# A change to a kernel

A Trainium2 kernel in raw Bass. Each change is traced through the code before it is run; then its result is given, and at the end why.

## The inputs

From the reference program:

~~~python
D_MODEL = 1024
BATCH = 1
SEQ = 256
DEPTH = 1
HEAD_DIM = 64
ROPE_THETA = 10000.0
EPS = 1e-6
NEG_INF = -1e30
DIL_GROUPS = ((128, 1), (512, 4), (2048, 16))
N_DIL_GROUPS = 3
DIL_HEADS_PER_GROUP = 4
DIL_HEADS = N_DIL_GROUPS * DIL_HEADS_PER_GROUP
DIL_WIDTH = DIL_HEADS * HEAD_DIM
DIL_OUT = DIL_HEADS_PER_GROUP * HEAD_DIM
DIFF_HEADS = D_MODEL // (2 * HEAD_DIM)
DIFF_QK_WIDTH = DIFF_HEADS * 2 * HEAD_DIM
DIFF_V_WIDTH = DIFF_HEADS * 2 * HEAD_DIM
DIFF_Q_BLOCK = 128
N_BRANCHES = 2
GATE_WIDTH = N_BRANCHES * D_MODEL
IN_WIDTH = 3 * DIL_WIDTH + 2 * DIFF_QK_WIDTH + DIFF_V_WIDTH + GATE_WIDTH
IN_SPLITS = (DIL_WIDTH, 2 * DIL_WIDTH, 3 * DIL_WIDTH,
             3 * DIL_WIDTH + DIFF_QK_WIDTH,
             3 * DIL_WIDTH + 2 * DIFF_QK_WIDTH,
             3 * DIL_WIDTH + 2 * DIFF_QK_WIDTH + DIFF_V_WIDTH)
PEER_HEADS = 8
PEER_N_KEYS = 128
PEER_N_EXPERTS = PEER_N_KEYS * PEER_N_KEYS
PEER_TOPK = 16
PEER_QUERY_DIM = 256
PEER_CHUNK = 128
CHUNK = 64
def setup_inputs(seed=0):
    out = dict(first_inputs(seed))
    for name, value in second_inputs(seed + 1).items():
        if name != "x":
            out[name + "_2"] = value
    return out
def setup_inputs(seed=0):
    import zlib
    import numpy as np
    out = dict(_drawn_inputs(seed))
    spreads = {}
    factors = {'norm1_g': 4.375,
     'b_gate': 6.56,
     'qn_a': 7.009,
     'kn_a': 8.0,
     'qn_b': 7.135,
     'kn_b': 8.0,
     'lam_q1': 2.89,
     'lam_q2': 8.0,
     'lam_k2': 4.349,
     'subln_g': 4.967,
     'norm2_g': 2.798,
     'hgrn_norm_2': 3.943,
     'xattn_norm_2': 7.337,
     'mem_norm_2': 3.67,
     'b_group_2': 23.988,
     'b_expert_2': 45.721,
     'final_norm_2': 8.021,
     'ffn_norm_2': 7.932}
    for name, (base, spread) in spreads.items():
        noise = np.random.default_rng([zlib.crc32(name.encode()), seed]).standard_normal(out[name].shape)
        drawn = base * np.exp(spread * noise) if base else spread * noise
        out[name] = __import__('jax').numpy.asarray(drawn.astype(out[name].dtype))
    for name, factor in factors.items():
        out[name] = (out[name] * factor).astype(out[name].dtype)
    return out
~~~

## The kernel

This version passes the check below. Parts that the changes do not touch are left out, as marked.

~~~python
import concourse.bass as bass
from concourse import mybir
from contextlib import ExitStack
import math
P = 128
S = 256
TT = S // P
D = 1024
DC = D // P
HD = 64
A_SLOTS, A_GROUPS = 4, 3
A_HEADS = A_SLOTS * A_GROUPS
# ... lines 13 to 25 left out
N_KEYS, PH, TOPK = 128, 8, 16
# ... lines 27 to 30 left out
RH = 4
SEG = 64
LEVELS = 7
XH, XD = 4, 256
N_EXP, N_GRP, PER_GRP = 16, 4, 4
FE = 512
UW = 2048
NP = N_KEYS // 2
NB = NP // 2
NE = 8
GT = 8
GC = 32
ADA_GROUPS = 6 * D // UW
U_IN = ADA_GROUPS * DC
IN_BLOCKS = IN_W // 512
ADA_LATE = (ADA_GROUPS - 1) * DC
def in_at(k):
    return DC + k
U_PA = U_IN + 2 * IN_BLOCKS + 1
U_PB = U_PA + 1
U_WO = U_PB + 4
U_WQ = U_WO + 4
U_PEER = U_WQ + 8
U_MIX = U_PEER + 2 * NP
MIX_T = 5 * CW // 256
U_KV = U_MIX + MIX_T + 4
U_WO2 = U_KV + 8
U_XQ = U_WO2 + 4
# ... lines 59 to 64 stand in the diff
M_UNITS = 6 * STEPS
RAW_RING, W_RING = 6, 4
def m_in(s):
# ... lines 68 to 70 left out
T_H1, T_OA, T_OB, T_MIXED, T_H2, T_MIX, T_MEM, T_YB, T_HX, T_HF = range(10)
ROWS = {t: TT * (n + 1) for n, t in enumerate(t for t in range(10) if t != T_OA)}
T_GROUPS = [4, 1, 4, 4, 4, 4, 4, 2, 4, 4]
T_BASE = [sum(T_GROUPS[:k]) for k in range(11)]
def hybrid_block_then_mixer_memory_moe_kernel(nc, io):
# ... lines 76 to 79 left out
    with ctx:
        def sb(name, shape, dt=f32):
            return ctx.enter_context(nc.sbuf_tensor(name, shape, dt))
        def sem(name):
            return ctx.enter_context(nc.semaphore(name))
        raw = sb("raw", [P, 2, UW])
        whi = sb("whi", [P, 2, UW], f32r)
        wlo = sb("wlo", [P, 2, UW], f32r)
        X = sb("X", [P, TT, D])
        H = sb("H", [P, TT, D])
        thi = sb("thi", [P, DC, S], f32r)
# ... lines 91 to 96 stand in the diff
        iota = sb("iota", [P, S])
        SM = sb("SM", [P, 280])
        with nc.sbuf_tensor("BIG", [P, 16384], f32) as big_tensor:
            BIG = big_tensor
        whi_b = sb("whi_b", [P, 2, UW], f32r)
        wlo_b = sb("wlo_b", [P, 2, UW], f32r)
        ps = ctx.enter_context(nc.psum_tensor("ps", [P, 8, 512], f32))
# ... lines 104 to 109 left out
        cT, siluc = col(DC), col(DC)
# ... lines 111 to 172 left out
        routeT = MOD[:, 1024:1792].rearrange("p (q t) -> p q t", q=3)
        G = big.rearrange("p (j t) -> p j t", t=S)
        one_a = [mid[:, i * 1024:(i + 1) * 1024].rearrange("p (t n) -> p t n", t=GT) for i in range(2)]
        one_b = [mid[:, 2048 + i * 1024:3072 + i * 1024].rearrange("p (t n) -> p t n", t=GT) for i in range(2)]
        g_stage = [a.rearrange("p (j t) -> p j t", t=GC)
                   for a in (H[:, :, :].rearrange("p t n -> p (t n)"), MOD[:, 2048:4096])]
        g_spill = nc.dram_tensor("g_spill", (S // GC, P, N_KEYS // 2, GC), f32).ap()
# ... lines 180 to 185 stand in the diff
        hv = big[:, 5120:6144].rearrange("p (t n) -> p t n", t=TT)
        hg = big[:, 6144:7168].rearrange("p (t n) -> p t n", t=TT)
        conv_u = big[:, 7168:8192].rearrange("p (b t) -> p b t", b=4)
# ... lines 189 to 234 left out
        before = lup
# ... lines 236 to 244 left out
        raw_loaded = [sem("raw_loaded0"), sem("raw_loaded1")]
        unit_hi, unit_split, unit_used = sem("unit_hi"), sem("unit_split"), sem("unit_used")
# ... lines 247 to 257 left out
        rows_ready, tr_done, tr_hi, tr_lo = sem("rows_ready"), sem("tr_done"), sem("tr_hi"), sem("tr_lo")
# ... lines 259 to 269 left out
            sem("b_pv"), sem("b_out"))
        ob_sqd, ob_ms, ob_std = sem("ob_sqd"), sem("ob_ms"), sem("ob_std")
        gate_shift, gate_exp, routed, route_tr, route_in = (
# ... lines 273 to 278 stand in the diff
            sem("lev_full"), sem("lev_free"))
        conv_ready, conv_hi, conv_lo, ro_full, ro_copied, ro_sq, ro_ms, ro_std = (
            sem("conv_ready"), sem("conv_hi"), sem("conv_lo"), sem("ro_full"),
# ... lines 282 to 313 left out
        SPLIT_U = U_IN
# ... lines 315 to 317 left out
        def tr_place(t, k, first=0):
            if t == T_OA:
                return slice(0, 2), slice(0, S)
            per_tile = T_GROUPS[t] // TT
            tt, c = k // per_tile, first + 4 * (k % per_tile)
            return slice(c, c + 4), slice(tt * P, (tt + 1) * P)
        block = ctx.enter_context(nc.Block())
        @block.sync
        def _(sp):
# ... lines 327 to 342 stand in the diff
                if s == STEPS - PER_GRP:
                    sp.wait_ge(over_ready, 1)
                    over = sp.value_load(over_at[0:1, 0:1], min_val=0, max_val=6 * PER_GRP * (N_GRP - 1))
                def expert(e, k):
                    if e < N_EXP:
                        return stream[U_MOE + 6 * e + k, :, :]
                    at = over + (U_MOE + 6 * (e - N_EXP) + k)
                    return stream[bass.ds(at, 1), :, :].rearrange("a p n -> (a p) n")
# ... lines 351 to 357 left out
            for t in range(TT):
                sp.wait_ge(out_ready, t + 1)
                sp.dma_start(io["out"][t * P:(t + 1) * P, :], H[:, t, :]).then_inc(out_stored, 16)
            sp.wait_ge(out_stored, 16 * TT)
        @block.gpsimd
        def _(pool):
            nc.gpsimd.iota(iota[:, :], [[1, S]], base=0, channel_multiplier=0,
                           allow_small_or_imprecise_dtypes=True).then_inc(consts_ready, 1)
            nc.gpsimd.iota(pidx, [[0, 1]], base=0, channel_multiplier=1,
                           allow_small_or_imprecise_dtypes=True).then_inc(consts_ready, 1)
            nc.gpsimd.memset(ident[:, :], 0.0).then_inc(pool_chain, 1)
# ... lines 369 to 378 stand in the diff
            pool.wait_ge(unit_used, 2)
            pool.dma_start(b_gate, io["b_gate"].partition_broadcast(P)).then_inc(b_gate_loaded, 16)
# ... lines 381 to 387 left out
            pool.wait_ge(rope_done, TT)
            pool.wait_ge(rows_ready, ROWS[T_OB])
# ... lines 390 to 403 stand in the diff
                                   g_spill[:, :, bass.ds(2 * i + j, 1), :].rearrange("c p j t -> p (c j) t")
                                   ).then_inc(g_loaded, 16)
# ... lines 406 to 411 left out
            pool.wait_ge(rows_ready, ROWS[T_MIX])
            load_gain(3)
            pool.wait_ge(rows_ready, ROWS[T_MEM])
            load_gain(4)
            pool.wait_ge(rows_ready, ROWS[T_HX])
            load_gain(5)
            pool.dma_start(wr[:, :, :], io["router"].rearrange("p (c n) -> p c n", c=DC)).then_inc(router_loaded, 16)
            pool.dma_start(r_bias, io["router_b"].partition_broadcast(P)).then_inc(router_loaded, 16)
            pool.wait_ge(rows_ready, ROWS[T_HF])
            load_gain(6)
        @block.scalar
        def _(act):
# ... lines 424 to 429 left out
            def hi(u, off=0, at=None, at_off=None):
                s = u - SPLIT_U
                at, at_off = (u, off) if at is None else (at, at_off)
                act.wait_ge(raw_loaded[u % 2], 16 * (at // 2 + 1) + 8 * at_off)
                if s >= 2:
                    act.wait_ge(unit_used, s - 1 + off)
                nc.scalar.activation(whi[:, u % 2, :], raw[:, u % 2, :], ACT.Copy).then_inc(unit_hi, 1)
            def used(u, off=0):
                act.wait_ge(unit_used, u - SPLIT_U + 1 + off)
# ... lines 439 to 451 left out
            def tr_high(t, first=0):
                for k in range(T_GROUPS[t]):
# ... lines 454 to 456 left out
                    nc.scalar.activation(thi[:, chunks, tokens], ps[:, 4 + g % 2, :].rearrange(
                        "p (c t) -> p c t", t=tokens.stop - tokens.start), ACT.Copy).then_inc(tr_hi, 1)
# ... lines 459 to 523 left out
            for g in range(0, NQK // 4 * TT, 2):
                act.wait_ge(qkT_done, g + 1)
                t, b4 = g % TT, g // TT
                nc.scalar.activation(qkT[:, 4 * b4:4 * b4 + 4, t * P:(t + 1) * P],
                                     ps[:, 4 + g % 4, :].rearrange("p (b t) -> p b t", b=4), ACT.Copy).then_inc(qkT_even, 1)
# ... lines 529 to 539 left out
            def b_copy(h):
                act.wait_ge(b_tr, h + 1)
                nc.scalar.activation(b_pT[h % 2], ps[:, 4 + h % 2, :], ACT.Copy).then_inc(b_trT, 1)
# ... lines 543 to 559 left out
            hi(U_PA + 1)
# ... lines 561 to 565 left out
            hi(U_PA + 2)
            tr_high(T_OB)
            for u in range(U_PB, U_WO):
                hi(u + 2)
            tr_high(T_MIXED)
            for u in range(U_WO, U_WQ):
                hi(u + 2)
            norm(1, X, x_ready, (1, 2))
            tr_high(T_H2)
            def head_scores(h):
                act.wait_ge(keys_scored, h + 1)
                nc.scalar.activation(mid[:, 0:TT * 2048].rearrange("p (t n) -> p t n", t=TT)[:, :, 256 * h:256 * (h + 1)],
# ... lines 578 to 584 stand in the diff
            head_scores(PH - 1)
            def kept_exp(t):
# ... lines 587 to 648 stand in the diff
            nc.scalar.activation(lb, lb, ACT.Exp).then_inc(lb_exp, 1)
            norm(3, mem, mem_loaded, (16, 16))
            for u in range(MIX_T):
                hi(U_MIX + u + 2)
                evac(N_MT + u, U_MIX + u, mixT[:, 2 * u:2 * u + 2, :].rearrange("p b t -> p (b t)"))
# ... lines 654 to 656 left out
            hi(U_MIX + MIX_T + 2)
            act.wait_ge(f_ready, 1)
            nc.scalar.activation(dec, sig, ACT.Ln).then_inc(f_log, 1)
            hi(U_MIX + MIX_T + 3)
            for t in range(TT):
                evac(N_MV + t, U_MIX + MIX_T + 1, hv[:, t, :])
            hi(U_KV)
            hi(U_KV + 1)
            for t in range(TT):
                evac(N_MV + 2 + t, U_MIX + MIX_T + 3, hg[:, t, :], ACT.Silu)
            act.wait_ge(conv_ready, 1)
            nc.scalar.activation(conv_phi, conv_y, ACT.Copy).then_inc(conv_hi, 1)
# ... lines 669 to 686 left out
            for t in range(TT):
                act.wait_ge(ro_full, t + 1)
                nc.scalar.activation(ro[:, t, :], ps[:, 4 + t, :], ACT.Copy).then_inc(ro_copied, 1)
# ... lines 690 to 706 left out
            def x_out(h):
                act.wait_ge(xo_full, h + 1)
                nc.scalar.activation(thi[:, 2 * h:2 * h + 2, :].rearrange("p c t -> p (c t)"),
                                     ps[:, 6 + h % 2, :], ACT.Copy).then_inc(xo_hi, 1)
            x_exp(0)
            for i in range(XH * TT):
# ... lines 713 to 716 left out
                nc.scalar.activation(x_pT[h % 2][:, :, t * P:(t + 1) * P],
                                     ps[:, 4 + i % 2, 0:S].rearrange("p (k t) -> p k t", k=TT),
                                     ACT.Copy).then_inc(x_trT, 1)
# ... lines 720 to 724 left out
            def m_high(m):
# ... lines 726 to 728 left out
                else:
                    act.wait_ge(unit_used, U_XO + (2 if m < 2 else 4) - SPLIT_U)
                nc.scalar.activation(m_whi[m % W_RING], m_raw[m % RAW_RING], ACT.Copy).then_inc(m_hi, 1)
# ... lines 732 to 734 left out
            for k in (0, 2):
                act.wait_ge(hf_tr, k + 1)
                nc.scalar.activation(hT[:, 4 * (k % 2):4 * (k % 2) + 4, k // 2 * P:(k // 2 + 1) * P],
                                     ps[:, 4 + k, :].rearrange("p (c t) -> p c t", c=4), ACT.Copy).then_inc(hf_even, 1)
# ... lines 739 to 742 left out
            def gathered_high(b):
                for q in range(2):
                    act.wait_ge(rows_moved, 2 * b + q + 1)
                    nc.scalar.activation(thi[:, 4 * q:4 * q + 4, b % 2 * P:(b % 2 + 1) * P],
                                         ps[:, 5 + q, :].rearrange("p (c t) -> p c t", c=4), ACT.Copy).then_inc(rows_hi, 1)
            def hidden_high(s):
                act.wait_ge(hid_tr, s + 1)
                nc.scalar.activation(phi[:, s % 2, :], ps[:, 2, :], ACT.Copy).then_inc(hid_hi, 1)
            def rows_out(b):
                act.wait_ge(m_used, m_down(PER_GRP * (b + 1) - 1) + 2)
                for h in range(2):
                    nc.scalar.activation(y_rows[:, h * 512:(h + 1) * 512], ps[:, 3 + h, :], ACT.Copy).then_inc(y_copied, 1)
# ... lines 755 to 779 left out
        def _(dve):
            chain = [0]
            def mark(ins):
                chain[0] += 1
                ins.then_inc(dve_chain, 1)
# ... lines 785 to 792 stand in the diff
                dve.wait_ge(unit_used, u - SPLIT_U + 1 + off)
            def tr_low(t, first=0):
                for k in range(T_GROUPS[t]):
                    g = T_BASE[t] + k
                    chunks, tokens = tr_place(t, k, first)
                    dve.wait_ge(tr_hi, g + 1)
                    nc.vector.tensor_tensor(tlo[:, chunks, tokens], ps[:, 4 + g % 2, :].rearrange(
                        "p (c t) -> p c t", t=tokens.stop - tokens.start), thi[:, chunks, tokens].bitcast(f32),
                        ALU.subtract).then_inc(tr_lo, 1)
# ... lines 802 to 827 left out
            def root_mean(stat, width, ready, ms, rooted, count):
                dve.wait_ge(*ready)
                nc.vector.tensor_scalar(stat, stat, 1.0 / width, EPS, ALU.mult, ALU.add).then_inc(ms, 1)
                dve.wait_ge(rooted, count)
# ... lines 832 to 837 left out
            def ada_sum(u):
                g, c = u // DC, u % DC
                at = u if g == 0 else U_PA - ADA_LATE + u - DC
                dve.wait_ge(raw_loaded[at % 2], 16 * (at // 2 + 1))
                if c:
                    dve.wait_ge(unit_split, at)
# ... lines 844 to 848 left out
                last.then_inc(unit_split, 1)
            def ada_rows(g):
                dve.wait_ge(ada_full, g + 1)
                for m in range(4):
                    row = 4 * g + m
                    plus = 1.0 if row // 2 in (1, 4) else 0.0
                    got, out = ps[:, ada_bank(g) + m, :], MOD[:, row * 512:(row + 1) * 512]
# ... lines 856 to 880 left out
            dve.wait_ge(rows_ready, ROWS[T_H1])
# ... lines 882 to 1058 left out
            for t in range(TT):
                rows = obv[:, t * B_HEADS:(t + 1) * B_HEADS, :]
                nc.vector.tensor_tensor(rows, rows, subln.unsqueeze(1).broadcast_to([P, B_HEADS, P]),
                                        ALU.mult).then_inc(rows_ready, 1)
            def group(n, u, t, h, mul, out, first, last_sem, total=None):
                used(u)
                cols = slice(h * 512, (h + 1) * 512)
# ... lines 1066 to 1122 left out
            for t in range(TT):
# ... lines 1124 to 1161 left out
                for s in range(2):
                    pick = score[s].rearrange("p (k j) -> p k j", j=TOPK)
                    mark(nc.vector.tensor_tensor(pick, half_f[s].unsqueeze(2).broadcast_to([P, PH * TOPK, TOPK]),
                                                 iota[:, 0:TOPK].unsqueeze(1).broadcast_to([P, PH * TOPK, TOPK]),
                                                 ALU.is_equal))
                    settle()
                    pick4 = score[s].rearrange("p (h k j) -> p h k j", h=PH, k=TOPK)
                    mark(nc.vector.tensor_tensor(pick4, pick4,
                                                 top_f[:, :, s, :].unsqueeze(2).broadcast_to([P, PH, TOPK, TOPK]),
# ... lines 1171 to 1175 left out
                nc.vector.tensor_tensor(gate_e, best_v, best_v[:, :, 0:1].broadcast_to([P, PH, TOPK]),
                                        ALU.subtract).then_inc(gate_shift, 1)
# ... lines 1178 to 1180 left out
                mark(nc.vector.reciprocal(gate_r, gate_s))
                settle()
                nc.vector.tensor_tensor(route[:, t, 2, :].rearrange("p (h k) -> p h k", h=PH), gate_e,
# ... lines 1184 to 1205 stand in the diff
                gelu, out = buffers or (act_s[i % 2], act_w[i % 2])
                dve.wait_ge(gelu_done, i + 1 + off)
                nc.vector.tensor_tensor(out.rearrange("p (j t) -> p j t", j=2), gelu.rearrange("p (j t) -> p j t", j=2),
                                        G[:, bass.ds(place + 2 * off, 2), :], ALU.mult).then_inc(w_done, 1)
# ... lines 1210 to 1237 stand in the diff
                mark(nc.vector.tensor_tensor(mid[:, n * 512:(n + 1) * 512], ps[:, n, :], g2[:, cols], ALU.mult))
                if n % 2:
                    t = n // 2
# ... lines 1241 to 1243 left out
            lo(U_MIX + 1)
            dve.wait_ge(x_ready, 2 * TT)
            norm(2, X, rows_ready)
            tr_low(T_MIX)
            mark(nc.vector.tensor_copy(lint, iota[:, 0:P]))
            mark(nc.vector.tensor_scalar(lup, iota[:, 0:P], pidx, None, ALU.is_gt))
# ... lines 1250 to 1261 left out
            nc.vector.tensor_tensor(lb, lb2[:, RH:2 * RH], lb2[:, 0:RH], ALU.subtract).then_inc(lb_diff, 1)
# ... lines 1263 to 1342 left out
            def collect(l):
                dve.wait_ge(lev_full, l + 1)
                bank = 4 + 2 * (l % 2)
# ... lines 1346 to 1352 left out
                for t in range(TT):
                    got = ps[:, bank + t, :].rearrange("p (h n) -> p h n", h=RH)
# ... lines 1355 to 1363 left out
            for l in range(1, LEVELS + 2):
# ... lines 1365 to 1368 left out
                if l == 1:
                    dve.wait_ge(conv_hi, 1)
                    nc.vector.tensor_tensor(conv_plo, conv_y, conv_phi.bitcast(f32), ALU.subtract).then_inc(conv_lo, 1)
# ... lines 1372 to 1384 left out
            for t in range(TT):
                nc.vector.tensor_tensor(H[:, t, 0:CW], ro[:, t, :], hg[:, t, :], ALU.mult).then_inc(rows_ready, 1)
            tr_low(T_YB, 4)
            def residual(n0, u0, ahead):
                for b in range(2):
                    if 2 * b < ahead:
                        lo(u0 + 2 * b + 2)
                    for t in range(TT):
                        n = n0 + 2 * b + t
                        used(u0 + 2 * b + 1)
                        cols = slice(b * 512, (b + 1) * 512)
# ... lines 1396 to 1411 left out
            def x_low(h):
                dve.wait_ge(xo_hi, h + 1)
                nc.vector.tensor_tensor(tlo[:, 2 * h:2 * h + 2, :],
                                        ps[:, 6 + h % 2, :].rearrange("p (c t) -> p c t", c=2),
                                        thi[:, 2 * h:2 * h + 2, :].bitcast(f32), ALU.subtract).then_inc(xo_lo, 1)
# ... lines 1417 to 1429 left out
            def m_low(m):
                dve.wait_ge(m_hi, m + 1)
                nc.vector.tensor_tensor(m_wlo[m % W_RING], m_raw[m % RAW_RING], m_whi[m % W_RING].bitcast(f32),
                                        ALU.subtract).then_inc(m_lo, 1)
# ... lines 1434 to 1456 left out
            nc.vector.tensor_tensor(lv, lv, r_sum.unsqueeze(2).broadcast_to([P, TT * NG5, 4]),
                                    ALU.subtract).then_inc(r_ready, 1)
# ... lines 1459 to 1486 left out
            count = ps[:, 7, TT * N_GRP:(TT + 1) * N_GRP]
# ... lines 1488 to 1499 left out
            def slots_of(b):
                for t in range(TT):
                    nc.vector.tensor_scalar(to_slot[:, b, t, :], iota[:, 0:P], dest[:, t:t + 1], -float(SLOTS * b),
                                            ALU.subtract, ALU.is_equal).then_inc(slots_ready, 1)
# ... lines 1504 to 1521 left out
            def gathered_low(b):
                for q in range(2):
                    dve.wait_ge(rows_hi, 2 * b + q + 1)
                    at = slice(b % 2 * P, (b % 2 + 1) * P)
                    nc.vector.tensor_tensor(tlo[:, 4 * q:4 * q + 4, at], ps[:, 5 + q, :].rearrange("p (c t) -> p c t", c=4),
                                            thi[:, 4 * q:4 * q + 4, at].bitcast(f32), ALU.subtract).then_inc(rows_lo, 1)
# ... lines 1528 to 1537 left out
            def hidden_low(s):
                dve.wait_ge(hid_hi, s + 1)
                nc.vector.tensor_tensor(plo[:, s % 2, :], ps[:, 2, :], phi[:, s % 2, :].bitcast(f32),
                                        ALU.subtract).then_inc(hid_lo, 1)
            def add_rows(b, t):
                for h in range(2):
                    cols = slice(h * 512, (h + 1) * 512)
                    dve.wait_ge(y_back, 4 * b + 2 * t + h + 1)
                    nc.vector.tensor_tensor(X[:, t, cols], X[:, t, cols], ps[:, 5 + h, :], ALU.add).then_inc(y_added, 1)
# ... lines 1547 to 1589 left out
        def _(pe):
            def mm3(out, ahi, alo, bhi, blo, start, stop):
                nc.tensor.matmul(out, ahi, bhi, start=start, stop=False)
# ... lines 1593 to 1599 stand in the diff
            def transposes(t, src):
                if t == T_OA:
                    pe.wait_ge(a_out, A_SLOTS * TT)
                for k in range(T_GROUPS[t]):
                    g = T_BASE[t] + k
                    chunks, tokens = tr_place(t, k)
                    if t != T_OA:
                        pe.wait_ge(rows_ready, ROWS[t] - TT + tokens.start // P + 1)
                    if g >= 2:
                        pe.wait_ge(tr_lo, g - 1)
# ... lines 1610 to 1615 left out
            def split_rows(t):
                pe.wait_ge(tr_lo, T_BASE[t + 1])
            def rows_of(c, rows):
                return thi[:, c, rows], tlo[:, c, rows]
            def block_rows(n, u, off=0, uoff=0, at=None, units=(0, 1), source=rows_of):
# ... lines 1621 to 1623 left out
                for k in units:
                    arrived((u if at is None else at) + k, uoff)
                    s = (u + k) % 2
                    for t in range(TT):
                        for c in range(4):
                            rows = slice(t * P, (t + 1) * P)
                            cols = slice(c * 512, (c + 1) * 512)
                            ahi, alo = source(4 * k + c, rows)
                            last = mm3(ps[:, (n + t) % 4, :], ahi, alo, whi[:, s, cols], wlo[:, s, cols],
                                       k == 0 and c == 0, k == 1 and c == 3)
                    last.then_inc(unit_used, 1)
            def block_T(out, u, uoff=0):
                arrived(u, uoff)
                s = u % 2
                for fb in range(2):
                    for c in range(DC):
                        cols = slice(c * 256 + fb * P, c * 256 + (fb + 1) * P)
                        last = mm3(out[:, fb * S:(fb + 1) * S], whi[:, s, cols], wlo[:, s, cols],
                                   thi[:, c, :], tlo[:, c, :], c == 0, c == DC - 1)
# ... lines 1643 to 1649 stand in the diff
                    last = nc.tensor.matmul(ps[:, ada_bank(g) + m, :], ones, ada_acc[g][:, m * 512:(m + 1) * 512],
                                            start=True, stop=True)
                last.then_inc(ada_full, 1)
            pe.wait_ge(ones_ready, 1)
            ada_sums(0, DC)
# ... lines 1655 to 1659 left out
            with pe.Fori(0, (IN_BLOCKS - 2) // 2) as i:
# ... lines 1661 to 1664 left out
            for t in range(TT):
                n = N_PA - 2 + t
                free_bank(n)
                for c in range(DC):
                    rows = slice(t * P, (t + 1) * P)
                    cols = slice(c * 256, (c + 1) * 256)
                    last = mm3(ps[:, n % 4, 0:256], thi[:, c, rows], tlo[:, c, rows], whi[:, u % 2, cols],
                               wlo[:, u % 2, cols], c == 0, c == DC - 1)
            last.then_inc(unit_used, 1)
# ... lines 1674 to 1782 left out
            for n in range(4):
                t, h = n // 2, n % 2
                free_bank(N_PA + n)
                for c in range(2):
                    cols = slice(c * D + h * 512, c * D + (h + 1) * 512)
# ... lines 1788 to 1790 left out
            last.then_inc(unit_used, 1)
# ... lines 1792 to 1799 left out
            transposes(T_H2, H)
            split_rows(T_H2)
            def head_scores(h):
# ... lines 1803 to 1806 left out
                for t in range(TT):
                    for k in range(2):
                        last = nc.tensor.matmul(ps[:, n_scores(h) % 4, (2 * t + k) * P:(2 * t + k + 1) * P],
                                                qT[:, 2 * h + k, t * P:(t + 1) * P], keysT[:, 2 * h + k, :],
# ... lines 1811 to 1816 stand in the diff
            head_scores(PH - 1)
            u0 = U_PEER
            def scores_of(i, u, off=0, uoff=0):
                if i >= 2:
# ... lines 1821 to 1827 stand in the diff
                if q == 2:
                    pe.wait_ge(route_in, 1)
                for t in range(TT):
# ... lines 1831 to 1850 stand in the diff
                pe.wait_ge(w_lo, i + 1 + off)
                for j in range(2):
                    for t in range(TT):
                        for h in range(2):
                            rows = slice(j * S + t * P, j * S + (t + 1) * P)
                            cols = slice(j * D + h * 512, j * D + (h + 1) * 512)
                            last = mm3(ps[:, 2 * t + h, :], phi[:, i % 2, rows], plo[:, i % 2, rows],
# ... lines 1858 to 1874 stand in the diff
                group_T(N_MT + u, U_MIX + u)
            for b in range(2):
                block_rows(N_MV + 2 * b, U_MIX + MIX_T + 2 * b)
# ... lines 1878 to 1901 left out
            for t in range(TT):
                for h in range(RH):
                    cols = slice(h * P, (h + 1) * P)
# ... lines 1905 to 1929 left out
            def x_values(h):
# ... lines 1931 to 1933 left out
                for c in range(2):
                    for k in range(TT):
                        cols = slice(h * XD + c * P, h * XD + (c + 1) * P)
# ... lines 1937 to 1958 left out
            for k in range(4):
                t = k // 2
                pe.wait_ge(rows_ready, ROWS[T_HF] - TT + t + 1)
# ... lines 1962 to 2005 left out
            def gate_up(s, bank):
# ... lines 2007 to 2011 left out
                for c in range(DC):
                    cols = slice(c * 256, (c + 1) * 256)
# ... lines 2014 to 2023 left out
            def down(s):
# ... lines 2025 to 2028 left out
                for k in range(2):
                    u = m_down(s) + k
                    pe.wait_ge(m_lo, u + 1)
                    for c in range(2):
                        rows = slice((2 * k + c) * P, (2 * k + c + 1) * P)
                        for h in range(2):
                            cols = slice(c * D + h * 512, c * D + (h + 1) * 512)
# ... lines 2036 to 2069 left out
def _stream(i):
# ... lines 2071 to 2074 left out
    def cols(w):
# ... lines 2076 to 2132 left out
~~~

## The check

Each version is built for the chip and then run in the instruction-level simulator with its race detector on. The run must end, and the outputs must be finite and agree with the reference within bounds. A version can fail by a data race, a semaphore race, a deadlock, NaN or inf, wrong values, a read of memory that it has not written, or a refusal by the build. The simulator fills memory that was never written with NaN and refuses most reads of bytes that still belong to an earlier tile. The race detector takes semaphore waits and drains, with what follows from them, as order. Queue order serves between TensorE's matmuls and transposes, except in the row-tile case below; on another engine it does not order a compute instruction's write after an earlier compute instruction's read, whatever the distance. It also counts as data races, when nothing orders them, two engines on one PSUM bank and 32-partition quadrant, reads included; two matmuls from different row tiles of one tiling mode into one bank and quadrant; and two Pool instructions in which different Q7 cores both read or both write the same 16 partitions, the cores being counted from each operand's start partition. A wait on an engine's compute instruction covers its earlier compute instructions. Most reads of SBUF or PSUM bytes last written under another tensor's name are refused, padding included.

## Change 1, to the kernel above

~~~diff
--- before.py
+++ after.py
@@ -59,6 +59,19 @@
 U_XO = U_XQ + 4
 U_MOE = U_XO + 4
 NU = U_MOE + 6 * N_EXP
+EARLY, KEPT = 16, 6
+WHOLE_0, WHOLE_1 = U_WQ + 2, U_PEER + EARLY
+WHOLE = WHOLE_1 - WHOLE_0
+def at_u(i):
+    return U_PEER + i if i < EARLY else U_PEER + 2 * EARLY + max(0, 2 * (i - EARLY) - 1)
+def at_v(i):
+    return U_PEER + EARLY + i if i < EARLY else min(U_PEER + 2 * EARLY + 2 + 2 * (i - EARLY), U_MIX - 1)
+def u_from(i):
+    return U_PEER + i if i < NE else U_PEER + 2 * NE + max(0, 2 * (i - NE) - 1)
+def v_from(i):
+    return U_PEER + NE + i if i < NE else min(U_PEER + 2 * NE + 2 + 2 * (i - NE), U_MIX - 1)
+def splits(u):
+    return u if u < WHOLE_1 else u - WHOLE
 SLOTS = P
 N_BLK = N_GRP + 1
 STEPS = N_BLK * PER_GRP
@@ -91,6 +104,8 @@
         tlo = sb("tlo", [P, DC, S], f32r)
         MOD = sb("MOD", [P, 6 * D])
         MID = sb("MID", [P, 7168])
+        with nc.sbuf_tensor("h2T", [P, DC, S], f32) as h2T_tensor:
+            h2T = h2T_tensor
         phi = sb("phi", [P, 2, 512], f32r)
         plo = sb("plo", [P, 2, 512], f32r)
         ident = sb("ident", [P, P])
@@ -180,6 +195,11 @@
         act_s = [mid[:, 4096 + i * 512:4608 + i * 512] for i in range(2)]
         act_w = [mid[:, 5120 + i * 512:5632 + i * 512] for i in range(2)]
         early = act_w + act_s + [a[:, i * 512:(i + 1) * 512] for a in (gain, MOD[:, 4096:5120]) for i in range(2)]
+        s_spill = nc.dram_tensor("s_spill", (EARLY - KEPT, P, 512), f32).ap()
+        def early_in(i):
+            return early[i] if i < KEPT else early[KEPT + i % 2]
+        def early_out(i):
+            return early[i] if i < KEPT else early[4 + (i + 2 - KEPT) % 4]
         mixT = big[:, 0:20 * S].rearrange("p (b t) -> p b t", b=20)
         conv_phi, conv_plo = (a[:, :, :].rearrange("p j (c t) -> p (j c) t", t=S) for a in (phi, plo))
         cb, cc, cx, hq, hz = (mixT[:, 4 * k:4 * k + 4, :] for k in range(5))
@@ -273,6 +293,7 @@
             sem("gate_shift"), sem("gate_exp"), sem("routed"), sem("route_tr"), sem("route_in"))
         oa_ready, ob_ready, g_full, g_free = sem("oa_ready"), sem("ob_ready"), sem("g_full"), sem("g_free")
         g_spilled, g_loaded = [sem("g_spilled0"), sem("g_spilled1")], sem("g_loaded")
+        h2_joined, s_spilled, s_loaded = sem("h2_joined"), [sem("s_spilled0"), sem("s_spilled1")], sem("s_loaded")
         gelu_done, w_done, w_hi, w_lo = sem("gelu_done"), sem("w_done"), sem("w_hi"), sem("w_lo")
         lb_diff, lb_exp, z_sig, f_ready, f_log, lev_d, lev_exp, lev_qk, lev_full, lev_free = (
             sem("lb_diff"), sem("lb_exp"), sem("z_sig"), sem("f_ready"), sem("f_log"), sem("lev_d"), sem("lev_exp"), sem("lev_qk"),
@@ -327,16 +348,27 @@
             stream = io["stream"]
             for k in range(2):
                 sp.dma_start(raw[:, k, :], stream[k, :, :]).then_inc(raw_loaded[k], 16)
-            with sp.Fori(1, U_MOE // 2) as i:
-                for k in range(2):
-                    sp.wait_ge(unit_split, 2 * i + (k - 1))
-                    sp.dma_start(raw[:, k, :], stream[bass.ds(2 * i + k, 1), :, :].rearrange("a p n -> (a p) n")
-                                 ).then_inc(raw_loaded[k], 16)
+            def stream_units(first, last, whole):
+                with sp.Fori(first // 2, last // 2) as i:
+                    for k in range(2):
+                        sp.wait_ge(unit_split, 2 * i + (k - 1 - whole))
+                        sp.dma_start(raw[:, k, :], stream[bass.ds(2 * i + k, 1), :, :].rearrange("a p n -> (a p) n")
+                                     ).then_inc(raw_loaded[k], 16)
+            stream_units(2, WHOLE_0 + 2, 0)
+            apart = {at_u(i): u_from(i) for i in range(NP)} | {at_v(i): v_from(i) for i in range(NP)}
+            resume = U_PEER + 2 * EARLY + 2
+            for u in range(WHOLE_0 + 2, resume):
+                if u - 2 < WHOLE_1:
+                    sp.wait_ge(unit_used, u - 2 - SPLIT_U + 1)
+                else:
+                    sp.wait_ge(unit_split, splits(u - 2) + 1)
+                sp.dma_start(raw[:, u % 2, :], stream[apart.get(u, u), :, :]).then_inc(raw_loaded[u % 2], 16)
+            stream_units(resume, U_MOE, WHOLE)
             def load(m, unit):
                 if m >= RAW_RING:
                     sp.wait_ge(m_lo, m - RAW_RING + 1)
                 elif m >= 4:
-                    sp.wait_ge(unit_split, U_MOE + m - 5)
+                    sp.wait_ge(unit_split, splits(U_MOE) + m - 5)
                 sp.dma_start(m_raw[m % RAW_RING], unit).then_inc(m_loaded[m % RAW_RING], 16)
             sp.wait_ge(rows_ready, ROWS[T_YB])
             for s in range(STEPS):
@@ -369,10 +401,6 @@
             pool.wait_ge(pool_chain, 1)
             nc.gpsimd.affine_select(out=ident[:, :], in_=ident[:, :], compare_op=ALU.not_equal, fill=1.0, base=0,
                                     pattern=[[-1, P]], channel_multiplier=1).then_inc(consts_ready, 1)
-            def lo(u):
-                pool.wait_ge(unit_hi, u - SPLIT_U + 1)
-                nc.gpsimd.tensor_tensor(wlo[:, u % 2, :], raw[:, u % 2, :], whi[:, u % 2, :].bitcast(f32),
-                                        ALU.subtract).then_inc(unit_split, 1)
             def load_gain(j):
                 pool.dma_start(gain, io["gains"][j, :].partition_broadcast(P)).then_inc(gain_loaded, 16)
             load_gain(0)
@@ -390,14 +418,23 @@
             load_gain(1)
             pool.wait_ge(rows_ready, ROWS[T_MIXED])
             pool.dma_start(keysT, io["keysT"].rearrange("p (b n) -> p b n", b=NHH)).then_inc(keys_loaded, 16)
-            pool.wait_ge(rows_ready, ROWS[T_H2])
-            for u in range(U_WQ + 2, U_PEER + NE + 2):
-                if u == U_WQ + 2:
-                    pool.wait_ge(unit_split, u)
-                lo(u)
+            pool.wait_ge(tr_lo, T_BASE[T_H2 + 1])
+            nc.gpsimd.tensor_tensor(h2T[:, :, :], thi[:, :, :].bitcast(f32), tlo[:, :, :].bitcast(f32), ALU.add
+                                    ).then_inc(h2_joined, 1)
             for b in range(2):
                 pool.wait_ge(g_spilled[b], 16 * (S // GC // 2))
-            with pool.Fori(0, NB) as i:
+            for b in range(2):
+                pool.wait_ge(s_spilled[b], 16 * ((EARLY - KEPT) // 2))
+            for i in range(EARLY):
+                if i + 4 >= KEPT and i + 4 < EARLY:
+                    if i + 4 >= KEPT + 2:
+                        pool.wait_ge(w_lo, i + 1)
+                    pool.dma_start(early_out(i + 4), s_spill[i + 4 - KEPT, :, :]).then_inc(s_loaded, 16)
+                pool.wait_ge(w_done, i + 1)
+                for j in range(2):
+                    pool.dma_start(G[:, 2 * i + j:2 * i + j + 1, :].rearrange("p j (c t) -> p (j c) t", t=GC),
+                                   g_spill[:, :, 2 * i + j, :].rearrange("c p t -> p c t")).then_inc(g_loaded, 16)
+            with pool.Fori(EARLY, NB) as i:
                 pool.wait_ge(w_done, i + 1)
                 for j in range(2):
                     pool.dma_start(G[:, bass.ds(2 * i + j, 1), :].rearrange("p j (c t) -> p (j c) t", t=GC),
@@ -578,7 +615,6 @@
                                      ps[:, n_scores(h) % 4, :].rearrange("p (t n) -> p t n", t=TT), ACT.Copy
                                      ).then_inc(acc_free, 1)
             for h in range(PH):
-                hi(U_WQ + h + 2)
                 evac(n_query(h), U_WQ + h, qT[:, 2 * h:2 * h + 2, :].rearrange("p b t -> p (b t)"))
                 if h:
                     head_scores(h - 1)
@@ -587,62 +623,68 @@
                 act.wait_ge(gate_shift, t + 1)
                 nc.scalar.activation(gate_e, gate_e, ACT.Exp).then_inc(gate_exp, 1)
             u0 = U_PEER
+            def early_act(i):
+                used(at_u(i))
+                if i >= KEPT + 2:
+                    act.wait_ge(s_spilled[i % 2], 16 * ((i - KEPT) // 2))
+                bank = 4 + i % 2 if i < NE else i % 2
+                nc.scalar.activation(early_in(i), ps[:, bank, :], ACT.Gelu).then_inc(gelu_done, 1)
+                if i >= KEPT:
+                    act.wait_ge(gelu_done, i + 1)
+                    act.dma_start(s_spill[i - KEPT, :, :], early_in(i)).then_inc(s_spilled[i % 2], 16)
             for i in range(NE):
-                hi(u0 + i + 2)
-                used(u0 + i)
-                nc.scalar.activation(early[i], ps[:, 4 + i % 2, :], ACT.Gelu).then_inc(gelu_done, 1)
+                early_act(i)
                 if i == NE // 2:
                     kept_exp(0)
             kept_exp(1)
             for q in range(3):
                 act.wait_ge(route_tr, q + 1)
                 nc.scalar.activation(routeT[:, q, :], ps[:, 4 + q % 2, 0:S], ACT.Copy).then_inc(route_in, 1)
-            def gates_out(i, first):
-                per = GC // GT
-                for b in range(2):
-                    for k in range(per):
-                        n = b * per + k
-                        act.wait_ge(g_full, 2 * per * i + (n + 1))
-                        got = (ps[:, 4 + 2 * (n % 2):6 + 2 * (n % 2), :].rearrange("p a n -> p (a n)")
-                               .rearrange("p (t j) -> p j t", j=N_KEYS))
-                        nc.scalar.activation(G[:, :, bass.ds(2 * GC * i + n * GT, GT)], got[:, 0:2 * NB, :],
-                                             ACT.Copy).then_inc(g_free, 1)
-                        if k == 0 and not first:
-                            act.wait_ge(g_spilled[b], 16 * i)
-                        nc.scalar.activation(g_stage[b][:, :, k * GT:(k + 1) * GT], got[:, 2 * NB:, :],
-                                             ACT.Copy).then_inc(g_free, 1)
-                    act.wait_ge(g_free, 4 * per * i + 2 * per * (b + 1))
-                    act.dma_start(g_spill[bass.ds(2 * i + b, 1), :, :, :].rearrange("c p j t -> (c p) j t"),
-                                  g_stage[b]).then_inc(g_spilled[b], 16)
-            gates_out(0, True)
-            with act.Fori(1, S // (2 * GC)) as i:
-                gates_out(i, False)
+            for n in range(S // GT):
+                c, k = n // (GC // GT), n % (GC // GT)
+                act.wait_ge(g_full, n + 1)
+                got = (ps[:, 4 + 2 * (n % 2):6 + 2 * (n % 2), :].rearrange("p a n -> p (a n)")
+                       .rearrange("p (t j) -> p j t", j=N_KEYS))
+                nc.scalar.activation(G[:, :, n * GT:(n + 1) * GT], got[:, 0:2 * NB, :], ACT.Copy).then_inc(g_free, 1)
+                if k == 0 and c >= 2:
+                    act.wait_ge(g_spilled[c % 2], 16 * (c // 2))
+                nc.scalar.activation(g_stage[c % 2][:, :, k * GT:(k + 1) * GT], got[:, 2 * NB:, :],
+                                     ACT.Copy).then_inc(g_free, 1)
+                if k == GC // GT - 1:
+                    act.wait_ge(g_free, 2 * (n + 1))
+                    act.dma_start(g_spill[c:c + 1, :, :, :].rearrange("c p j t -> (c p) j t"),
+                                  g_stage[c % 2]).then_inc(g_spilled[c % 2], 16)
+                if k == 0 and c:
+                    early_act(NE + c - 1)
+                if n == S // GT - 2:
+                    hi(at_v(0))
+            early_act(EARLY - 1)
+            hi(at_v(1))
             def gated_high(i, off=0, source=None):
                 act.wait_ge(w_done, i + 1 + off)
                 nc.scalar.activation(phi[:, i % 2, :], act_w[i % 2] if source is None else source, ACT.Copy
                                      ).then_inc(w_hi, 1)
             def expert_act(i, off=0):
-                used(u1 if i == NE else u1 + 2 * (i - NE) - 1, 2 * off)
+                used(at_u(i), 2 * off)
                 nc.scalar.activation(act_s[i % 2], ps[:, 4 + i % 2, :], ACT.Gelu).then_inc(gelu_done, 1)
                 gated_high(i, off)
-            for i in range(NE):
+            for i in range(EARLY):
                 if i >= 2:
-                    hi(u0 + NE + i)
-                gated_high(i, 0, early[i])
-            u1 = u0 + 2 * NE
-            hi(u1)
-            hi(u1 + 1)
-            hi(u1 + 2)
-            expert_act(NE)
-            hi(u1 + 3)
-            expert_act(NE + 1)
-            hi(u1 + 4)
-            with act.Fori(0, (NP - NE - 2) // 2) as r:
+                    hi(at_v(i))
+                gated_high(i, 0, early_out(i))
+            hi(at_u(EARLY))
+            hi(at_u(EARLY + 1))
+            hi(at_v(EARLY))
+            expert_act(EARLY)
+            hi(at_u(EARLY + 2))
+            expert_act(EARLY + 1)
+            hi(at_v(EARLY + 1))
+            with act.Fori(0, (NP - EARLY - 2) // 2) as r:
                 for k in (1, 2):
-                    hi(u1 + 2 * k + 3, 4 * r)
-                    expert_act(NE + k + 1, 2 * r)
-                    hi(u1 + 2 * k + 4, 4 * r)
-            hi(u0 + 2 * NP + 1)
+                    hi(at_u(EARLY + k + 2), 4 * r)
+                    expert_act(EARLY + k + 1, 2 * r)
+                    hi(at_v(EARLY + k + 1), 4 * r)
+            hi(U_MIX + 1)
             norm(2, X, x_ready, (3, 4))
             tr_high(T_MIX)
             act.wait_ge(lb_diff, 1)
@@ -785,8 +827,7 @@
             def settle():
                 dve.wait_ge(dve_chain, chain[0])
             def lo(u, off=0):
-                s = u - SPLIT_U
-                dve.wait_ge(unit_hi, s + 1 + off)
+                dve.wait_ge(unit_hi, splits(u) - SPLIT_U + 1 + off)
                 nc.vector.tensor_tensor(wlo[:, u % 2, :], raw[:, u % 2, :], whi[:, u % 2, :].bitcast(f32),
                                         ALU.subtract).then_inc(unit_split, 1)
             def used(u, off=0):
@@ -1184,22 +1225,19 @@
                                         gate_r.unsqueeze(2).broadcast_to([P, PH, TOPK]), ALU.mult).then_inc(routed, 1)
             dve.wait_ge(routed, TT)
             dve.wait_ge(route_in, 3)
-            def one_hots(i, first):
-                for k in range(2):
-                    if not first:
-                        dve.wait_ge(g_full, 2 * i + (k - 1))
-                    nc.vector.tensor_tensor(one_a[k], iota[:, 0:P].unsqueeze(1).broadcast_to([P, GT, P]),
-                                            routeT[:, 0, bass.ds(2 * GT * i + GT * k, GT)].unsqueeze(2)
-                                            .broadcast_to([P, GT, P]), ALU.is_equal).then_inc(oa_ready, 1)
-                    for q in range(GT):
-                        tok = bass.ds(2 * GT * i + (GT * k + q), 1)
-                        last = nc.vector.tensor_scalar(one_b[k][:, q, :], iota[:, 0:P], routeT[:, 1, tok],
-                                                       routeT[:, 2, tok], ALU.is_equal, ALU.mult)
-                    last.then_inc(ob_ready, 1)
-            one_hots(0, True)
-            with dve.Fori(1, S // (2 * GT)) as i:
-                one_hots(i, False)
-            u0 = U_PEER
+            for n in range(S // GT):
+                k = n % 2
+                if n >= 2:
+                    dve.wait_ge(g_full, n - 1)
+                nc.vector.tensor_tensor(one_a[k], iota[:, 0:P].unsqueeze(1).broadcast_to([P, GT, P]),
+                                        routeT[:, 0, n * GT:(n + 1) * GT].unsqueeze(2).broadcast_to([P, GT, P]),
+                                        ALU.is_equal).then_inc(oa_ready, 1)
+                for q in range(GT):
+                    tok = slice(n * GT + q, n * GT + q + 1)
+                    last = nc.vector.tensor_scalar(one_b[k][:, q, :], iota[:, 0:P], routeT[:, 1, tok],
+                                                   routeT[:, 2, tok], ALU.is_equal, ALU.mult)
+                last.then_inc(ob_ready, 1)
+            lo(at_v(0))
             dve.wait_ge(g_free, 2 * S // GT)
             def gated(i, off=0, place=None, buffers=None):
                 place = 2 * (i if place is None else place)
@@ -1210,28 +1248,30 @@
                 dve.wait_ge(w_hi, i + 1 + off)
                 nc.vector.tensor_tensor(plo[:, i % 2, :], out, phi[:, i % 2, :].bitcast(f32),
                                         ALU.subtract).then_inc(w_lo, 1)
-            dve.wait_ge(unit_split, u0 + NE + 2)
-            for i in range(NE):
+            for i in range(EARLY):
+                if i == 1:
+                    lo(at_v(1))
                 if i >= 2:
-                    lo(u0 + NE + i)
-                gated(i, buffers=(early[i], early[i]))
-            u1 = u0 + 2 * NE
-            lo(u1)
-            lo(u1 + 1)
-            lo(u1 + 2)
-            gated(NE)
-            lo(u1 + 3)
-            gated(NE + 1)
-            lo(u1 + 4)
-            for first, count, place in ((NE + 2, NB - NE - 2, NE + 2), (NB, NP - NB, 0)):
+                    lo(at_v(i))
+                if i >= KEPT:
+                    dve.wait_ge(s_loaded, 16 * (i - KEPT + 1))
+                gated(i, buffers=(early_out(i), early_out(i)))
+            lo(at_u(EARLY))
+            lo(at_u(EARLY + 1))
+            lo(at_v(EARLY))
+            gated(EARLY)
+            lo(at_u(EARLY + 2))
+            gated(EARLY + 1)
+            lo(at_v(EARLY + 1))
+            for first, count, place in ((EARLY + 2, NB - EARLY - 2, EARLY + 2), (NB, NP - NB, 0)):
                 if first == NB:
                     dve.wait_ge(g_loaded, 32 * NB)
                 with dve.Fori(0, count // 2) as r:
                     for k in range(2):
                         i = first + k
-                        lo(u1 + 2 * (i - NE) + 1, 4 * r)
+                        lo(at_u(i + 1), 4 * r)
                         gated(i, 2 * r, place + k)
-                        lo(u1 + 2 * (i - NE) + 2, 4 * r)
+                        lo(at_v(i), 4 * r)
             used(U_MIX - 1)
             for n in range(4):
                 cols = slice(n % 2 * 512, (n % 2 + 1) * 512)
@@ -1593,7 +1633,7 @@
                 nc.tensor.matmul(out, ahi, blo, start=False, stop=False)
                 return nc.tensor.matmul(out, alo, bhi, start=False, stop=stop)
             def arrived(u, off=0):
-                pe.wait_ge(unit_split, u + 1 + off)
+                pe.wait_ge(unit_split, splits(u) + 1 + off)
             def free_bank(n, off=0):
                 if n >= 4:
                     pe.wait_ge(acc_free, n - 3 + off)
@@ -1643,7 +1683,21 @@
                 last.then_inc(unit_used, 1)
             def group_T(n, u):
                 free_bank(n)
-                block_T(ps[:, n % 4, :], u)
+                if u < WHOLE_0 or u >= WHOLE_1:
+                    block_T(ps[:, n % 4, :], u)
+                else:
+                    whole_T(ps[:, n % 4, :], u)
+            def whole_T(out, u, quarters=range(4)):
+                if 0 in quarters:
+                    pe.wait_ge(raw_loaded[u % 2], 16 * (u // 2 + 1))
+                for q in quarters:
+                    fb = q // 2
+                    for c in range(q % 2 * 4, q % 2 * 4 + 4):
+                        cols = slice(c * 256 + fb * P, c * 256 + (fb + 1) * P)
+                        last = nc.tensor.matmul(out[:, fb * S:(fb + 1) * S], raw[:, u % 2, cols], h2T[:, c, :],
+                                                start=c == 0, stop=c == DC - 1)
+                if 3 in quarters:
+                    last.then_inc(unit_used, 1)
             def ada_sums(g, units):
                 pe.wait_ge(unit_split, units)
                 for m in range(4):
@@ -1811,6 +1865,8 @@
                                                 start=True, stop=True)
                 last.then_inc(keys_scored, 1)
             for h in range(PH):
+                if h == 2:
+                    pe.wait_ge(h2_joined, 1)
                 group_T(n_query(h), U_WQ + h)
                 if h:
                     head_scores(h - 1)
@@ -1821,7 +1877,9 @@
                     pe.wait_ge(gelu_done, i - 1 + off)
                 block_T(ps[:, 4 + i % 2, :], u, uoff)
             for i in range(NE):
-                scores_of(i, u0 + i)
+                if i >= 2:
+                    pe.wait_ge(gelu_done, i - 1)
+                whole_T(ps[:, 4 + i % 2, :], at_u(i))
             pe.wait_ge(gelu_done, NE)
             pe.wait_ge(routed, TT)
             for q in range(3):
@@ -1831,20 +1889,22 @@
                     last = nc.tensor.transpose(ps[:, 4 + q % 2, t * P:(t + 1) * P], route[:, t, q, :], ident[:, :])
                 last.then_inc(route_tr, 1)
             pe.wait_ge(route_in, 3)
-            def gates(i, first):
-                for k in range(2):
-                    pe.wait_ge(oa_ready, 2 * i + (k + 1))
-                    pe.wait_ge(ob_ready, 2 * i + (k + 1))
-                    if not first:
-                        pe.wait_ge(g_free, 4 * i + 2 * (k - 1))
-                    out = ps[:, 4 + 2 * k:6 + 2 * k, :].rearrange("p a n -> p (a n)")
-                    for q in range(GT):
-                        last = nc.tensor.matmul(out[:, q * N_KEYS:(q + 1) * N_KEYS], one_a[k][:, q, :],
-                                                one_b[k][:, q, :], start=True, stop=True)
-                    last.then_inc(g_full, 1)
-            gates(0, True)
-            with pe.Fori(1, S // (2 * GT)) as i:
-                gates(i, False)
+            for n in range(S // GT):
+                k = n % 2
+                pe.wait_ge(oa_ready, n + 1)
+                pe.wait_ge(ob_ready, n + 1)
+                if n >= 2:
+                    pe.wait_ge(g_free, 2 * (n - 1))
+                out = ps[:, 4 + 2 * k:6 + 2 * k, :].rearrange("p a n -> p (a n)")
+                for q in range(GT):
+                    last = nc.tensor.matmul(out[:, q * N_KEYS:(q + 1) * N_KEYS], one_a[k][:, q, :],
+                                            one_b[k][:, q, :], start=True, stop=True)
+                last.then_inc(g_full, 1)
+                i = NE + n // 4
+                if n % 4 == 0 and i >= NE + 2:
+                    pe.wait_ge(gelu_done, i - 1)
+                whole_T(ps[:, i % 2, :], at_u(i), (n % 4,))
+            pe.wait_ge(gelu_done, EARLY)
             pe.wait_ge(g_free, 2 * S // GT)
             def values_of(i, u, off=0, uoff=0):
                 arrived(u, uoff)
@@ -1858,17 +1918,16 @@
                                        whi[:, u % 2, cols], wlo[:, u % 2, cols],
                                        i == 0 and j == 0, i == NP - 1 and j == 1)
                 last.then_inc(unit_used, 1)
-            for i in range(NE):
-                values_of(i, u0 + NE + i)
-            u1 = u0 + 2 * NE
-            scores_of(NE, u1)
-            scores_of(NE + 1, u1 + 1)
-            values_of(NE, u1 + 2)
-            with pe.Fori(0, (NP - NE - 2) // 2) as r:
+            for i in range(EARLY):
+                values_of(i, at_v(i))
+            scores_of(EARLY, at_u(EARLY))
+            scores_of(EARLY + 1, at_u(EARLY + 1))
+            values_of(EARLY, at_v(EARLY))
+            with pe.Fori(0, (NP - EARLY - 2) // 2) as r:
                 for k in (1, 2):
-                    scores_of(NE + k + 1, u1 + 2 * k + 1, 2 * r, 4 * r)
-                    values_of(NE + k, u1 + 2 * k + 2, 2 * r, 4 * r)
-            values_of(NP - 1, u0 + 2 * NP - 1)
+                    scores_of(EARLY + k + 1, at_u(EARLY + k + 1), 2 * r, 4 * r)
+                    values_of(EARLY + k, at_v(EARLY + k), 2 * r, 4 * r)
+            values_of(NP - 1, at_v(NP - 1))
             transposes(T_MIX, H)
             split_rows(T_MIX)
             for u in range(MIX_T):
~~~

### Trace

1. Diff inventory.
- Constants: `EARLY, KEPT = 16, 6`, range `WHOLE_0..WHOLE_1`, maps `at_u/at_v/u_from/v_from`, `splits`.
- `h2T` [P,8,256] f32 (8192 B), in a `with` that closes before `phi`, `plo`.
- `s_spill` in DRAM; `early_in/early_out` choose among the eight `early` buffers.
- Semaphores `h2_joined`, `s_spilled[2]`, `s_loaded`.
- SP: three load phases, gated by `unit_split` or `unit_used`.
- Pool: splitting removed, join into `h2T`, reloads of `s_spill`, `G` refill unrolled for i<16.
- ACT: `early_act`, unrolled gates, moved `hi`.
- DVE: `splits` in `lo`, unrolled one-hots, `gated` for 16 early.
- PE: `whole_T` on `raw` and `h2T`, quarters in banks 0 and 1 between gate matmuls.

2. Do the maps agree with the stream? Offsets from U_PEER: `at_u(16)`=32, `at_u(17)`=33, `at_v(16)`=34, `at_u(18)`=35. `u_from(16)`=31, `u_from(17)`=33, `v_from(16)`=34, `u_from(18)`=35. Every unit below `resume`=34 goes through `apart`, 32←31 included; from 34 up both are identical. At i=63, u is 125 and v is clipped to 127 in both. The maps agree.

3. SP waits. U_IN=24, U_PA is odd, so U_WQ and WHOLE_0 are even and the parity halves exactly. For u=WHOLE_0+2 the wait is `unit_used` of unit u-2. For u=U_PEER+18, u-2=WHOLE_1 and the wait is `splits(u - 2) + 1`. In the last phase `2 * i + (k - 1 - whole)` equals u-1-WHOLE, again unit u-2's split. One load per parity is in flight, so `raw_loaded` is unambiguous. The `load` wait also shifts by `splits(U_MOE)`.

4. `h2T` bytes. If the closed `with` frees them, `phi` and `plo` (4096 B each) may take them. Writer: Pool, after `tr_lo, T_BASE[T_H2 + 1]`, which follows ACT and PE work for those transposes, so earlier PE reads of `phi` are behind it. PE waits `h2_joined` at h==2, the first whole unit. The next `phi` write is `gated_high(0)`, which ACT issues after `early_act(EARLY - 1)` waited `used(at_u(15))`, the final `h2T` read. `plo` follows `w_hi`. Full 512-column slots are written before reads. Closed. The Pool add has SBUF operands only; the matmuls have two f32 SBUF operands and PSUM output.

5. Gates with quarters. Trip n=0: i=8, bank 0, quarter 0. Were banks 0 and 1 evacuated? PE passed `route_in, 3`, issued by ACT after its last `head_scores` copy, so yes. n=3 issues quarter 3 and `unit_used`; ACT at n=4 runs `early_act(8)`. n=8: i=10 waits `gelu_done` 9, given by that call; ACT needed only `g_full` 5 there. n=28: i=15 waits 14, given by `early_act(13)` at n=24. `early_act(15)` follows the loop, and PE waits `gelu_done, EARLY` before values write banks 0 to 3. The gate matmuls stay in banks 4 to 7, so they do not clear the open group's written-bits. `g_free` at n=2 asks 2, at n=31 asks 60; ACT's n=29 gives 60. No cycle.

6. Split hand-over. `hi(at_v(0))` at n=30 waits for unit offset 14 to be used, complete at PE n=27. DVE's `lo(at_v(0))` waits `splits(WHOLE_1) - SPLIT_U + 1`, exactly the next `unit_hi`. ACT steady loop, 23 trips: offsets 37,38,39,40 first; 125,126,127,128 last, then `hi(U_MIX + 1)`. DVE: 37..., second loop starts at `at_u(33)`=65=37+28 and ends at 128. PE agrees. `at_v(1)` is raised before `gated_high(0)` and lowered at i==1. Closed.

7. Spill side. i=6 and 7 use `early[6]`, `early[7]`; i=8 reuses `early[6]` after `s_spilled[0]`≥16; i=14 after 64. Each parity holds five DMAs, and Pool waits 16*5 on each. At any partial wait, is another DMA on that same semaphore in flight? Spill 8 is issued only after the wait for spill 6, so no. Each value has one meaning.

8. Reload side. Pool issues `pool.dma_start(early_out(i + 4), s_spill[i + 4 - KEPT, :, :]).then_inc(s_loaded, 16)` at i=2..11, loading tiles 6..15. Buffer reuse: load 8 goes to `early[4]` after `w_lo` 5, when tile 4 has been read by both ACT and DVE; load 10 goes to `early[6]` after `w_lo` 7. The buffers themselves are protected.

9. Now the count. DVE does `dve.wait_ge(s_loaded, 16 * (i - KEPT + 1))`: at i=6 it asks 16. Is load 6 the only one able to raise it? Pool trip 2 issues load 6 and waits `w_done` 3; trip 3 issues load 7 straight away, since i+4=7 is below KEPT+2 and has no `w_lo` wait. Trip 4 waits `w_lo` 5, then issues load 8; trip 5 waits `w_lo` 6 for load 9. None of these depends on load 6 having landed: `w_done` 3 and 4 and `w_lo` 5 and 6 come from tiles 2 to 5, which stay in place. So loads 6, 7, 8 and 9 may be in flight together on one semaphore. The value 16 may come from load 7, while `early[6]` is still being written.

10. Does issue order on the Pool queue close it? The Trainium skill's DMA page says two DMAs in flight on one semaphore can let the wait pass early, because the later one's engine completions fill the count, and that completion is not ordered by queue. At i=7 the ask is 32, again reachable without load 7. Middle case i=10: load 10 waits `w_lo` 7, load 11 `w_lo` 8, and the ask is 80, again with neighbours 11 to 13 possible. No line between Pool trips 2 and 5 waits on `s_loaded`. Both `s_spilled` and `g_spilled` are split by parity; `s_loaded` is not. The suspicion stands.

11. Is `g_loaded` the same? DVE waits only for the total `32 * NB` (1024 = 64 DMAs of 16), which needs all of them. `G` refill for i follows `w_done` i+1, after the read of those rows. Closed.

12. Late buffers: `expert_act(16)` writes `act_s[0]` after `hi` waits on used values units, hence after tile 2's reads. Load 15 is consumed before `transposes(T_MIX)`. The `load_gain(2)` lines are left out; nothing is assumed.

13. Weighing. Addressing, split counts, banks and the `h2T` overlay close. The standing fault is `s_loaded`: a wait for 16 that load 6 or load 7 can meet. The ambiguity exists by construction on every schedule of Pool trips 2 and 3, whatever the landing order. The unordered read of `early[6]` would be its consequence, so the semaphore race is expected to be met first. The doubt is whether the checker treats DMAs of one Pool queue as landing in order.

Verdict before the run: it fails with a semaphore race (chance of passing: 24 in 100).

### Result

The version failed with a semaphore race.

~~~text
SemaphoreRace: DVE (I-3728) waits for semaphore $182 s_loaded >= 16, which can be met by Pool (I-612) (incremented it to 16) and also by Pool (I-626) (incremented it to 64): on hardware the wait may pass after either.
~~~

## Trying a fix

Step 9 of the trace found it: DVE (I-3728) asks for load 6 with `s_loaded` >= 16. Pool (I-612), raising it to 16, fits load 6, and Pool (I-626), raising it to 64, fits load 9. Each load must follow its predecessor's completion; one Pool wait supplies that without another semaphore.

~~~diff
--- before.py
+++ after.py
@@ -430,4 +430,6 @@
                     if i + 4 >= KEPT + 2:
                         pool.wait_ge(w_lo, i + 1)
+                    if i + 4 > KEPT:
+                        pool.wait_ge(s_loaded, 16 * (i + 4 - KEPT))
                     pool.dma_start(early_out(i + 4), s_spill[i + 4 - KEPT, :, :]).then_inc(s_loaded, 16)
                 pool.wait_ge(w_done, i + 1)
~~~

Load 7 now waits for 16, load 8 for 32, and load 15 for 144, so every increment beyond a DVE count is ordered after the increments that count includes. Each new wait needs only loads already issued, so no cycle arises. Tile buffers keep their `w_lo` guards, and semaphore and space totals are unchanged. The main risk is a second fault hidden behind this early stop, perhaps in left-out lines. Chance of passing: 84 in 100.

The patched version passed the check.

The run confirms that the race on `s_loaded` is gone and that no second fault shows; the patched version was not run on a chip. The patch cures the fault with more order than needed: it gives up the overlap among the reloads, and Pool now waits for each load before issuing the next. "Each load must follow its predecessor's completion" is false: a semaphore for each of the four buffers, set on the Pool load and in DVE's wait, would also do.

## Why change 1 failed

The deciding rule is that a wait for a count of DMA increments is safe only against increments ordered after the wait, or after the increments that it counted. The Trainium skill's DMA page supplies the hardware side: SDMA engines finish independently, so two DMAs in flight on one semaphore can fill a count together. Before the change the eight early tiles stayed in their `early` buffers, with no reload to wait for.

A chip could be harmed: the page reports stale reads on trn2 from this pattern in one test program. Here `early[6]` still holds tile 14's Gelu until load 6 lands, so a wait that passes before then would give finite wrong values (not run).

The trace in hindsight. The cause reached is the real one. Step 9 decided it, counting loads 6 to 9 in flight against the ask of 16; step 10 added the skill's rule on shared semaphores. Recounted and holding: the reload waits, the spill count of 80 per parity, the 23 steady trips, and the unit offsets up to 128. The result settles step 13's doubt: the check does not take DMAs of one Pool queue as landing in order. Step 4's claim that earlier reads of `phi` are finished, and the overlay of `h2T`, rest partly on left-out lines. Step 12 left `load_gain(2)` open; the patched version's pass means no fault shows there in the simulator.

To carry over. When a change streams reloads into several buffers behind one semaphore, take each wait for less than the total and list the DMAs that it does not count. Each of them must be issued after that wait, or after all the DMAs that it counts have completed. One semaphore for each in-flight slot gives the first, if the slot's reuse follows the consumer's wait. A wait for the counted loads before the next one is issued gives the second.
